# A change to a kernel

A Trainium2 kernel in Tile for eight cores. Each change is traced through the code before it is run; then its result is given, and at the end why.

## The inputs

From the reference program:

~~~python
D_MODEL = 1024
BATCH = 1
SEQ = 256
DEPTH = 4
GRID_W = 64
CTX_LEN = 256
N_MIXERS = 3
N_MLA_LAYERS = (DEPTH + 2) // 3
N_NA_LAYERS = (DEPTH + 1) // 3
N_SWA_LAYERS = DEPTH // 3
D_FF = -(-8 * D_MODEL // (3 * 256)) * 256
NORM_EPS = 1e-6
ROPE_THETA = 10000.0
NEG_INF = -1e30
Q_BLOCK = 128
MLA_HEADS = D_MODEL // 128
MLA_Q_LORA = D_MODEL // 4
MLA_KV_LORA = D_MODEL // 4
MLA_NOPE = 128
MLA_ROPE = 64
MLA_V = 128
NA_HEADS = D_MODEL // 64
NA_HEAD_DIM = 64
NA_WIN_ROWS = 8
NA_WIN_COLS = 16
SWA_HEADS = D_MODEL // 64
SWA_KV_HEADS = SWA_HEADS // 8
SWA_HEAD_DIM = 64
SWA_WINDOW = 128
SWA_BLOCK = 128
kernel_name = "hybrid_mla_na_swa_dit_trunk"
_drawn_inputs = setup_float32
def setup_float32(seed: int = 0) -> dict:
    key = jax.random.key(0)
    keys = iter(jax.random.split(key, 32))
    D = D_MODEL
    def normal(shape, std=1.0):
        return jax.random.normal(next(keys), shape, jnp.float32) * std
    def weight(shape, fan_in, gain=1.0):
        return normal(shape, gain * fan_in ** -0.5)
    def norm_gain(shape):
        return 1.0 + normal(shape, 0.05)
    return {
        "x": normal((BATCH, SEQ, D)),
        "c": normal((BATCH, D)),
        "ctx": normal((BATCH, CTX_LEN, D)),
        "c_ctx": normal((D,)),
        "w_mod": weight((DEPTH, D, 6 * D), D, 0.5),
        "b_mod": normal((DEPTH, 6 * D), 0.02),
        "g_pre_mix": norm_gain((DEPTH, D)),
        "g_post_mix": norm_gain((DEPTH, D)),
        "g_pre_ffn": norm_gain((DEPTH, D)),
        "g_post_ffn": norm_gain((DEPTH, D)),
        "w_ffn_in": weight((DEPTH, D, 2 * D_FF), D),
        "w_ffn_out": weight((DEPTH, D_FF, D), D_FF),
        "mla_w_in": weight((N_MLA_LAYERS, D, MLA_Q_LORA + MLA_KV_LORA + MLA_ROPE), D),
        "mla_g_q": norm_gain((N_MLA_LAYERS, MLA_Q_LORA)),
        "mla_w_uq": weight((N_MLA_LAYERS, MLA_Q_LORA, MLA_HEADS * (MLA_NOPE + MLA_ROPE)), MLA_Q_LORA),
        "mla_g_kv": norm_gain((N_MLA_LAYERS, MLA_KV_LORA)),
        "mla_w_ukv": weight((N_MLA_LAYERS, MLA_KV_LORA, MLA_HEADS * (MLA_NOPE + MLA_V)), MLA_KV_LORA),
        "mla_w_o": weight((N_MLA_LAYERS, MLA_HEADS * MLA_V, D), MLA_HEADS * MLA_V),
        "na_w_qkv": weight((N_NA_LAYERS, D, 3 * NA_HEADS * NA_HEAD_DIM), D),
        "na_rpb": normal((N_NA_LAYERS, NA_HEADS, 2 * NA_WIN_ROWS - 1, 2 * NA_WIN_COLS - 1), 0.1),
        "na_w_o": weight((N_NA_LAYERS, NA_HEADS * NA_HEAD_DIM, D), NA_HEADS * NA_HEAD_DIM),
        "swa_w_qkv": weight((N_SWA_LAYERS, D, (SWA_HEADS + 2 * SWA_KV_HEADS) * SWA_HEAD_DIM), D),
        "swa_sink": normal((N_SWA_LAYERS, SWA_HEADS), 0.5),
        "swa_w_o": weight((N_SWA_LAYERS, SWA_HEADS * SWA_HEAD_DIM, D), SWA_HEADS * SWA_HEAD_DIM),
    }
def setup_float32(seed=0):
    import zlib
    import numpy as np
    out = dict(_drawn_inputs(seed))
    spreads = {}
    factors = {'mla_g_q': 6.902, 'na_rpb': 8.0, 'swa_sink': 24.796}
    for name, (base, spread) in spreads.items():
        noise = np.random.default_rng([zlib.crc32(name.encode()), seed]).standard_normal(out[name].shape)
        drawn = base * np.exp(spread * noise) if base else spread * noise
        out[name] = jnp.asarray(drawn.astype(out[name].dtype))
    for name, factor in factors.items():
        out[name] = (out[name] * factor).astype(out[name].dtype)
    return out
def setup_inputs():
    return {k: jnp.asarray(v).astype(jnp.bfloat16) for k, v in setup_float32(0).items()}
~~~

## The kernel

This version passes the check below. Parts that the changes do not touch are left out, as marked.

~~~python
import numpy as np
import ml_dtypes
import concourse.bass as bass
import concourse.tile as tile
from concourse import mybir
BF = mybir.dt.bfloat16
F32 = mybir.dt.float32
AF = mybir.ActivationFunctionType
OP = mybir.AluOpType
AX = mybir.AxisListType
GROUP = [list(range(8))]
ALL = ("core_a", "core_b", "hbm")
EPS = 1e-6
NEG = -1e30
T = 32
FF = 352
def input_shard_spec():
    return {
        "x": (None, ALL, None),
        "ctx": (None, ALL, None),
        "w_ffn_out": (None, ALL, None),
        "mla_w_uq": (None, None, ALL),
        "mla_w_ukv": (None, None, ALL),
        "na_rpb": (None, ALL, None, None),
        "swa_sink": (None, ALL),
    }
def _tables():
    t = np.arange(256)
    inv = 10000.0 ** (-np.arange(16, dtype=np.float64) / 16)
    ang = np.concatenate([(t // 64)[:, None] * inv, (t % 64)[:, None] * inv], axis=-1)
    cos, sin = np.cos(ang).T, np.sin(ang).T
    c2 = np.concatenate([cos, cos], 0)
    s2 = np.concatenate([-sin, sin], 0)
    p = np.arange(128)
    ident = np.eye(128)
    ones = np.ones((128, 128))
    pdup = ((p[:, None] % 64) == (p[None, :] % 64)).astype(np.float64)
    flip = ((p[:, None] // 64 == p[None, :] // 64) & (p[:, None] % 64 == 63 - p[None, :] % 64)).astype(np.float64)
    q = p[:, None]
    k = p[None, :]
    m0 = np.where(k <= q, 0.0, NEG)
    m1 = np.where(k >= q, 0.0, NEG)
    qc = 63 - (p % 64)
    cs = np.clip(qc - 8, 0, 48)
    kc = np.arange(64)
    nam = np.where((kc[None, :] >= cs[:, None]) & (kc[None, :] < cs[:, None] + 16), 0.0, NEG)
    first = np.concatenate([ident, ones], 1)
    rest = np.concatenate(
        [pdup, flip, np.concatenate([c2, s2], 0), np.concatenate([c2, c2], 0), np.concatenate([s2, s2], 0), m0, m1, nam], 1
    )
    ctxcs = np.zeros((128, 256))
    ctxcs[0:64] = 1.0
    cspe = np.concatenate([np.concatenate([c2, s2], 0), ctxcs], 1)
    bf = lambda a: np.ascontiguousarray(a.astype(ml_dtypes.bfloat16))
    return bf(first), bf(rest), bf(cspe)
def kernel(tc, ins, outs):
    nc = tc.nc
    first_np, rest_np, cspe_np = _tables()
    first_d = nc.inline_tensor(first_np, name="tab_first")
    rest_d = nc.inline_tensor(rest_np, name="tab_rest")
    cspe_d = nc.inline_tensor(cspe_np, name="tab_cspe")
    pid = nc.sync.partition_id()
    kv = pid // 4
    nc.scalar.preload_act_table_set("natural_log_exp_and_others")
    from contextlib import ExitStack
    with ExitStack() as es:
        cst = es.enter_context(tc.sbuf_pool(name="cst", bufs=1))
        wmp = es.enter_context(tc.sbuf_pool(name="wmp", bufs=3))
        wfp = es.enter_context(tc.sbuf_pool(name="wfp", bufs=2))
        wop = es.enter_context(tc.sbuf_pool(name="wop", bufs=2))
        wap = es.enter_context(tc.sbuf_pool(name="wap", bufs=1))
        act = es.enter_context(tc.sbuf_pool(name="act", bufs=2))
        big = es.enter_context(tc.psum_pool(name="big", bufs=6))
        stp = es.enter_context(tc.psum_pool(name="stp", bufs=1))
        paced = []
        def dma(out, in_, depth=2):
            d = nc.sync.dma_start(out=out, in_=in_)
            if len(paced) >= depth:
                tc.add_manual_dep(
                    d.ins,
                    paced[-depth].ins.name,
                    mybir.DependencyInfo(mybir.DependencyClass.Sync, mybir.DependencyReason.DATA),
                    reason="pace",
                )
            paced.append(d)
        qdma = nc.scalar.dma_start
        def c_tile(shape, dt, name):
            return cst.tile(shape, dt, name=name, tag=name)
        def a_tile(shape, dt, tag, bufs=None):
            if bufs is None:
                return act.tile(shape, dt, name=tag, tag=tag)
            return act.tile(shape, dt, name=tag, tag=tag, bufs=bufs)
        def bank(dt=F32):
            return big.tile([128, 512] if dt == F32 else [128, 1024], dt, name="bank", tag="bank")
        sm0 = c_tile([16, 128], BF, "sm0")
        sm1 = c_tile([34, 128], BF, "sm1")
        sm2 = c_tile([126, 128], BF, "sm2")
        rows = lambda nm: ins[nm][:, :].rearrange("l (k p) -> (l k) p", p=128)
        qdma(out=sm0[0:8, :], in_=rows("c"))
        qdma(out=sm0[8:16, :], in_=ins["c_ctx"][:].rearrange("(k p) -> k p", p=128))
        tf = c_tile([128, 256], BF, "tf")
        qdma(out=tf[:], in_=first_d[:, :])
        dma(out=sm1[0:2, :], in_=ins["b_mod"][0, 0:2048].rearrange("(m n) -> m n", m=2)[:, bass.ds(pid * 128, 128)], depth=8)
        xin = {"c": c_tile([32, 1024], BF, "xin_c"), "x": c_tile([32, 1024], BF, "xin_x")}
        qdma(out=xin["c"][:], in_=ins["ctx"][0, :, :])
        qdma(out=sm1[2:34, :], in_=rows("g_pre_mix"))
        qdma(out=xin["x"][:], in_=ins["x"][0, :, :])
        ident, ones = tf[:, 0:128], tf[:, 128:256]
        wm0 = wmp.tile([128, 8, 2, 128], BF, name="wmod", tag="wmod")
        src0 = ins["w_mod"][0, :, :].rearrange("(k p) n -> p k n", p=128)
        for m in range(2):
            dma(out=wm0[:, :, m, :], in_=src0[:, :, bass.ds(pid * 128 + m * 1024, 128)], depth=8)
        def load_bias():
            for a, nm in enumerate(["mla_g_q", "mla_g_kv"]):
                dma(out=sm2[22 + a * 4 : 26 + a * 4, :], in_=rows(nm), depth=8)
            for a, nm in enumerate(["g_post_mix", "g_pre_ffn", "g_post_ffn"]):
                dma(out=sm2[30 + a * 32 : 62 + a * 32, :], in_=rows(nm), depth=8)
            dma(out=sm2[0:4, :], in_=ins["b_mod"][0, 2048:6144].rearrange("(r m p) -> r m p", m=4, p=128)[bass.ds(pid, 1), :, :].rearrange("r m p -> (r m) p"), depth=8)
            for l in range(1, 4):
                dma(out=sm2[l * 6 - 2 : l * 6 + 4, :], in_=ins["b_mod"][l, :].rearrange("(r m p) -> r m p", m=6, p=128)[bass.ds(pid, 1), :, :].rearrange("r m p -> (r m) p"), depth=8)
        wmod = {}
        def load_wmod(i):
            src = ins["w_mod"][i, :, :].rearrange("(k p) n -> p k n", p=128)
            wmod[i] = []
            base, wid = (2048, 256) if i == 0 else (0, 384)
            for h in range(2):
                w = wmp.tile([128, 8, wid], BF, name="wmod", tag="wmod")
                for kk in range(2):
                    dma(
                        out=w[:, kk * 4 : kk * 4 + 4, :],
                        in_=src[:, kk * 4 : kk * 4 + 4, bass.ds(pid * (2 * wid) + base + h * wid, wid)],
                        depth=4 if i == 0 else 2,
                    )
                wmod[i].append(w)
        tr = c_tile([128, 1344], BF, "tr")
        cs_own = c_tile([128, 2, T], BF, "cs_own")
        mla = []
        def load_wo(src, dp=2):
            w = wop.tile([128, 8, 1024], BF, name="wo", tag="wo")
            src = src.rearrange("(k p) n -> p k n", p=128)
            for kk in range(4):
                dma(out=w[:, kk * 2 : kk * 2 + 2, :], in_=src[:, kk * 2 : kk * 2 + 2, :], depth=dp)
            return w
        def load_mla(j):
            d = {}
            dp = 4 if j == 0 else 2
            d["win"] = wap.tile([128, 8, 576], BF, name="mwin", tag="mwin")
            wsrc = ins["mla_w_in"][j, :, :].rearrange("(k p) n -> p k n", p=128)
            for kk in range(4):
                dma(out=d["win"][:, kk * 2 : kk * 2 + 2, :], in_=wsrc[:, kk * 2 : kk * 2 + 2, :], depth=8 if j == 0 else dp)
            if j == 0:
                load_bias()
                dma(out=tr[:], in_=rest_d[:, :], depth=dp)
                dma(out=cs_own[:], in_=cspe_d[:, :].rearrange("p (s n) -> p s n", s=2)[:, :, bass.ds(pid * T, T)], depth=dp)
            d["uq"] = wap.tile([128, 2, 256], BF, name="muq", tag="muq")
            dma(out=d["uq"][:, :, 0:192], in_=ins["mla_w_uq"][j, :, :].rearrange("(k p) n -> p k n", p=128), depth=dp)
            d["ukv"] = wap.tile([128, 2, 256], BF, name="mukv", tag="mukv")
            dma(out=d["ukv"][:], in_=ins["mla_w_ukv"][j, :, :].rearrange("(k p) n -> p k n", p=128), depth=dp)
            if j == 0:
                d["wo"] = load_wo(ins["mla_w_o"][j, :, :], dp)
            d["wpe"] = wap.tile([128, 8, 128], BF, name="mwpe", tag="mwpe")
            mla.append(d)
        def derive_mla(j):
            d = mla[j]
            e = nc.vector
            e.tensor_copy(d["wpe"][:, :, 0:64], d["win"][:, :, 512:576])
            e.tensor_copy(d["wpe"][:, :, 64:96], d["win"][:, :, 544:576])
            e.tensor_copy(d["wpe"][:, :, 96:128], d["win"][:, :, 512:544])
        def derive_uq(j):
            d = mla[j]
            nc.vector.tensor_copy(d["uq"][:, :, 192:224], d["uq"][:, :, 160:192])
            nc.vector.tensor_copy(d["uq"][:, :, 224:256], d["uq"][:, :, 128:160])
        ffn = []
        def load_ffn(i):
            dp = 3 if i == 0 else 2
            w = wfp.tile([128, 8, 2, FF], BF, name="fin", tag="fin")
            src = ins["w_ffn_in"][i, :, :].rearrange("(k p) (g n) -> p k g n", p=128, g=2)
            for g in range(2):
                for kk in range(2):
                    dma(out=w[:, kk * 4 : kk * 4 + 4, g, :], in_=src[:, kk * 4 : kk * 4 + 4, g, bass.ds(pid * FF, FF)], depth=dp)
            wo = wfp.tile([128, 3, 1024], BF, name="fout", tag="fout")
            for kk in range(2):
                dma(out=wo[:, kk, :], in_=ins["w_ffn_out"][i, kk * 128 : kk * 128 + 128, :], depth=dp)
            dma(out=wo[0:96, 2, :], in_=ins["w_ffn_out"][i, 256:352, :], depth=dp)
            ffn.append((w, wo))
        load_mla(0)
        load_wmod(0)
        pdup = tr[:, 0:128]
        flip = tr[:, 128:256]
        csx = tr[:, 256:512]
        c2t = tr[:, 512:768]
        s2t = tr[:, 768:1024]
        m0, m1 = tr[:, 1024:1152], tr[:, 1152:1280]
        nam = tr[:, 1280:1344]
        csc = c_tile([128, 1], F32, "csc")
        nc.vector.memset(csc[0:64, :], 1.0)
        nc.vector.memset(csc[64:128, :], 0.0)
        epsb = c_tile([128, 1], F32, "epsb")
        nc.vector.memset(epsb[:], EPS)
        load_ffn(0)
        load_wmod(1)
        naw = c_tile([128, 8, 3, 128], BF, "naw")
        nsrc = ins["na_w_qkv"][0, :, :].rearrange("(k p) (j n) -> p k j n", p=128, j=3)
        for j in range(3):
            for kk in range(2):
                dma(out=naw[:, kk * 4 : kk * 4 + 4, j, :], in_=nsrc[:, kk * 4 : kk * 4 + 4, j, bass.ds(pid * 128, 128)])
        nawo = load_wo(ins["na_w_o"][0, :, :])
        braw = c_tile([128, 2, 2, 256], BF, "braw")
        rpb = ins["na_rpb"]
        for h in range(2):
            for qr in range(4):
                src = bass.AP(rpb[:].tensor, h * 465 + (7 - qr) * 31 - 48, [[1, 64], [31, 4], [1, 64]])
                a = qr % 2
                dma(out=braw[a * 64 : a * 64 + 64, h, qr // 2, :].rearrange("p (r c) -> p r c", r=4), in_=src)
        load_ffn(1)
        load_wmod(2)
        sww = c_tile([128, 8, 4, 128], BF, "sww")
        swv = c_tile([128, 8, 64], BF, "swv")
        ssrc = ins["swa_w_qkv"][0, :, :].rearrange("(k p) n -> p k n", p=128)
        dma(out=sww[:, :, 0, :], in_=ssrc[:, :, bass.ds(pid * 128, 128)])
        dma(out=sww[:, :, 2, 0:64], in_=ssrc[:, :, bass.ds(kv * 64 + 1024, 64)])
        dma(out=swv[:], in_=ssrc[:, :, bass.ds(kv * 64 + 1152, 64)])
        swo = load_wo(ins["swa_w_o"][0, :, :])
        sinkr = c_tile([128, 2], BF, "sinkr")
        dma(out=sinkr[:], in_=ins["swa_sink"][:, :].partition_broadcast(128) if False else bass.AP(ins["swa_sink"][:].tensor, 0, [[0, 128], [1, 2]]))
        load_ffn(2)
        load_wmod(3)
        load_mla(1)
        mla[1]["wo"] = load_wo(ins["mla_w_o"][1, :, :])
        load_ffn(3)
        bias = c_tile([128, 2, 2, 256], BF, "bias")
        sinkp = c_tile([128, 2], F32, "sinkp")
        nsink = c_tile([128, 2], F32, "nsink")
        def derive_na():
            for h in range(2):
                for qt in range(2):
                    v = lambda t: t[:, h, qt, :].rearrange("p (r c) -> p r c", r=4)
                    nc.vector.scalar_tensor_tensor(
                        out=v(bias), in0=v(braw), scalar=8.0, in1=nam.unsqueeze(1).broadcast_to([128, 4, 64]), op0=OP.mult, op1=OP.add
                    )
        def derive_swa():
# ... lines 242 to 254 left out
        ps = bank(BF)
        nc.tensor.transpose(ps[:, 0:16], sm0[:, :], ident[0:16, 0:16])
        smT0 = c_tile([128, 16], F32, "smT0")
        nc.vector.tensor_copy(smT0[:], ps[:, 0:16])
        esc = c_tile([128, 16], F32, "esc")
        nc.scalar.activation(esc[:], smT0[:], AF.Exp, scale=-1.0)
        nc.vector.tensor_scalar(out=esc[:], in0=esc[:], scalar1=1e18, scalar2=1.0, op0=OP.min, op1=OP.add)
        nc.vector.reciprocal(esc[:], esc[:])
        sc = c_tile([128, 8, 2], BF, "sc")
        nc.vector.tensor_tensor(
            out=sc[:].rearrange("p k s -> p s k"),
# ... lines 266 to 270 left out
        for n in "cx":
            res[n] = c_tile([128, 8, T], F32, f"res_{n}")
        def tokens_in(n):
            psx = bank(BF)
            for k in range(8):
                nc.tensor.transpose(psx[:, k * 32 : k * 32 + 32], xin[n][:, k * 128 : k * 128 + 128], ident[0:32, 0:32])
            nc.vector.tensor_copy(res[n][:].rearrange("p k t -> p (k t)"), psx[:, 0:256])
        smT1 = c_tile([128, 34], F32, "smT1")
        ps = bank(BF)
        nc.tensor.transpose(ps[:, 0:34], sm1[:, :], ident[0:34, 0:34])
        nc.vector.tensor_copy(smT1[:], ps[:, 0:34])
        smT2 = c_tile([128, 126], F32, "smT2")
        def small2():
            ps = bank(BF)
            nc.tensor.transpose(ps[:, 0:126], sm2[:, :], ident[0:126, 0:126])
            nc.vector.tensor_copy(smT2[:], ps[:, 0:126])
        def gain(a, i):
            c0 = 2 if a == 0 else 30 + (a - 1) * 32
            return (smT1 if a == 0 else smT2)[:, c0 + i * 8 : c0 + i * 8 + 8]
        vec = [None] * 4
        stb = stp.tile([128, 512], F32, name="st", tag="st")
        stx = {"x": stb[:, 0:256], "c": stb[:, 256:512]}
        idle = stp.tile([128, 512], F32, name="idle", tag="idle")
        def warm(us):
            for _ in range(int(us / 0.107)):
                nc.tensor.matmul(idle[:, 0:256], ident, tf[:, 0:256], start=True, stop=True)
        def mod_part(i, part, ws, bsrc, cols, nm):
            ps = bank()[:, 0 : nm * 2]
# ... lines 299 to 308 left out
            M = c_tile([128, 8, nm * 2], F32, f"mods{i}{part}")
            with tc.collective(replica_groups=GROUP, shared_outs=[M[:]], sems=1, stream="m") as cc:
                (recv,) = cc.sems
                inc = cc.remote_dma_broadcast_einops(
# ... lines 313 to 317 left out
        def mod_vecs(i, mv, which):
            g = lambda a: gain(a, i).unsqueeze(2).broadcast_to([128, 8, 2])
            V = c_tile([128, len(which), 8, 2], F32, f"vec{i}{which}")
# ... lines 321 to 329 left out
            for w, m, nm in (("A", 0, "Bm"), ("F", 3, "Bf")):
                if w in which:
                    B = c_tile([128, 8, 2], BF, f"sh{i}{w}")
# ... lines 333 to 336 left out
        def mods0a():
            M = mod_part(0, "a", lambda k, m: wm0[:, k, m, :], smT1, 0, 2)
            mod_vecs(0, lambda m: M[:].rearrange("p r (m s) -> p m r s", s=2)[:, m], "A")
        def mods0b():
            M = mod_part(0, "b", lambda k, m: wmod[0][m // 2][:, k, m % 2 * 128 : m % 2 * 128 + 128], smT2, 0, 4)
            v = M[:].rearrange("p r (m s) -> p (r m) s", s=2).rearrange("p (j k) s -> p j k s", j=4)
            mod_vecs(0, lambda m: v[:, m - 2], "GFH")
        def mods(i):
            M = mod_part(i, "", lambda k, m: wmod[i][m // 3][:, k, m % 3 * 128 : m % 3 * 128 + 128], smT2, i * 6 - 2, 6)
            v = M[:].rearrange("p r (m s) -> p (r m) s", s=2).rearrange("p (j k) s -> p j k s", j=6)
            mod_vecs(i, lambda m: v[:, m], "AGFH")
        def rstd_of(n, sq, tag):
            q = stq[n] = 1 - stq.get(n, 0)
            st = stx[n][:, q * 32 : 32 + q * 32]
            for b in range(8):
                nc.tensor.matmul(st, ones, sq[:, b, :], start=b == 0, stop=b == 7)
            lr = a_tile([128, T], F32, f"l{tag}")
            r = a_tile([128, T], BF, tag)
            nc.scalar.activation(lr[:], st, AF.Ln, scale=1.0 / 1024.0, bias=epsb[:, 0:1])
            nc.scalar.activation(r[:], lr[:], AF.Exp, scale=-0.5)
            return r
        stq = {}
        def prenorm(n, A, B, first=False):
            sq = a_tile([128, 8, T], BF, f"sq_{n}")
            nc.scalar.activation(sq[:], res[n][:], AF.Square)
            y = a_tile([128, 8, T], BF, f"y_{n}", 1)
            rb = lambda r: r[:].unsqueeze(1).broadcast_to([128, 8, T])
            if first:
                r = rstd_of(n, sq, f"r_{n}")
                nc.vector.tensor_tensor(out=y[:], in0=res[n][:], in1=rb(r), op=OP.mult)
# ... lines 367 to 376 left out
        def gather(n, src, f):
            ev = a_tile([128, 8, f], BF, f"ev_{n}", 1)
            with tc.collective(replica_groups=GROUP, shared_outs=[ev[:]], sems=1, stream=n) as cc:
                (recv,) = cc.sems
                inc = cc.remote_dma_broadcast_einops(ev[:], src, remote_sem=recv, repeat="R p f -> S p R f")
                cc.wait_inc(recv, inc, acquire=[ev[:]])
            return ev
        def exchange(n, tx):
            rx = a_tile([128, 8, 256], BF, f"rx_{n}", 1)
            with tc.collective(replica_groups=GROUP, shared_outs=[rx[:]], sems=1, stream=n) as cc:
                (recv,) = cc.sems
                inc = cc.remote_dma_broadcast_einops(rx[:], tx[:], remote_sem=recv, rearrange="R p S f -> S p R f")
                cc.wait_inc(recv, inc, acquire=[rx[:]])
            return rx
        def heads_out(n, oT, wo):
            rx = a_tile([128, 8, T], BF, f"ra_{n}", 1)
            with tc.collective(replica_groups=GROUP, shared_outs=[rx[:]], sems=1, stream=n) as cc:
                (recv,) = cc.sems
                inc = cc.remote_dma_broadcast_einops(
# ... lines 396 to 398 left out
            def mm(o, u):
                for f in range(4):
                    fb = u * 4 + f
                    for r in range(8):
                        nc.tensor.matmul(
                            o[:, f * T : f * T + T], wo[:, r, fb * 128 : fb * 128 + 128], rx[:, r, :], start=r == 0, stop=r == 7
                        )
            yield 0.1, 2.0
            return mm
        def outproj(n, kt):
            tx = a_tile([128, 8, 256], BF, f"tx_{n}", 1)
            txv = tx[:].rearrange("p s (f t) -> p f s t", f=8)
            L = len(kt)
            groups = [(0, 1), (2, 3), (4, 5), (6,), (7,)]
            banks = [None] * 5
            def mm(g, ks, f):
                if banks[g] is None:
                    banks[g] = bank()
                fb = groups[g][f]
                for i in ks:
                    w, a = kt[i]
                    nc.tensor.matmul(
                        banks[g][:, f * 256 : f * 256 + 256], w[:, fb * 128 : fb * 128 + 128], a, start=i == 0, stop=i == L - 1
                    )
# ... lines 423 to 425 left out
            for g, fbs in enumerate(groups):
                for f in range(len(fbs)):
                    mm(g, range(L - 1, L) if L > 1 and g < 2 and f == 0 else range(L), f)
                w = len(fbs)
                src = banks[g][:, 0 : w * 256].rearrange("p (f s t) -> p f s t", f=w, s=8)
                dst = txv[:, fbs[0] : fbs[0] + w]
                if g % 2 == 0:
                    nc.scalar.copy(dst, src)
                else:
                    nc.vector.tensor_copy(dst, src)
# ... lines 436 to 439 left out
            def mm(o, u):
                for r in range(8):
                    nc.tensor.matmul(o[:, 0:128], ident, rx[:, r, u * 128 : u * 128 + 128], start=r == 0, stop=r == 7)
            return mm
        def residual(n, mm, G):
# ... lines 445 to 482 left out
                else:
                    h = a_tile([128, 256], BF, f"hf{m}_{n}", 1)
                    nc.vector.tensor_tensor(out=h[0:sz, :], in0=ps, in1=gs[m][0:sz, :], op=OP.mult)
                    kt.append((wo[0:sz, m, :], h[0:sz, :]))
                yield 0.86, 0.0
            return (yield from outproj(n, kt))
        def softmax(n, S, nk, scale, sink=None):
            u = smi[0] = (smi[0] + 1) % 4
            nm = a_tile([128, 1], F32, f"nm{u}_{n}")
            nc.vector.reduce_max(nm[:], S[:, 0 : nk * 128], axis=AX.X)
            if sink is None:
                nc.vector.tensor_scalar(out=nm[:], in0=nm[:], scalar1=-scale, scalar2=None, op0=OP.mult)
            else:
                nc.vector.tensor_scalar(out=nm[:], in0=nm[:], scalar1=-scale, scalar2=nsink[:, sink : sink + 1], op0=OP.mult, op1=OP.min)
            P = a_tile([128, nk * 128], BF, f"P_{n}", 4)
            sm = a_tile([128, 1], F32, f"sm{u}_{n}")
            nc.scalar.activation(P[:, 0 : nk * 128], S[:, 0 : nk * 128], AF.Exp, scale=scale, bias=nm[:], accum_out=sm[:])
            if sink is not None:
                ek = a_tile([128, 1], F32, f"ek{u}_{n}")
                nc.scalar.activation(ek[:], nm[:], AF.Exp, bias=sinkp[:, sink : sink + 1])
                nc.vector.tensor_tensor(out=sm[:], in0=sm[:], in1=ek[:], op=OP.add)
            nc.vector.reciprocal(sm[:], sm[:])
            nc.vector.tensor_scalar(out=P[:, 0 : nk * 128], in0=P[:, 0 : nk * 128], scalar1=sm[:], scalar2=None, op0=OP.mult)
            return P
        smi = [0]
        def transP(P, nk, PT, qt, e):
            pt = bank(BF)
            for k in range(nk):
                nc.tensor.transpose(pt[:, k * 128 : k * 128 + 128], P[:, k * 128 : k * 128 + 128], ident)
            o, i_ = PT[:, 0:nk, qt * 128 : qt * 128 + 128], pt[:, 0 : nk * 128].rearrange("p (k q) -> p k q", k=nk)
            if e:
                nc.scalar.copy(o, i_)
            else:
                nc.vector.tensor_copy(o, i_)
        mk = {}
        def mla_lat(n, j, h):
            d = mla[j]
            si = "xc".index(n)
            pv = bank()[:, 0 : 5 * T].rearrange("p (m t) -> p m t", m=5)
            for m in range(5):
                for k in range(8):
                    w = d["win"][:, k, m * 128 : m * 128 + 128] if m < 4 else d["wpe"][:, k, :]
                    nc.tensor.matmul(pv[:, m, :], w, h[:, k, :], start=k == 0, stop=k == 7)
            sq = a_tile([128, 4, T], BF, f"sl_{n}")
            nc.scalar.activation(sq[:], pv[:, 0:4, :], AF.Square)
            pe = a_tile([128, T], BF, f"pe_{n}")
            nc.vector.tensor_tensor(out=pe[:], in0=pv[:, 4, :], in1=cs_own[:, si, :], op=OP.mult)
            t2 = a_tile([128, 4, T], BF, f"t2_{n}")
            for a in range(2):
                gq = smT2[:, 22 + a * 4 + j * 2 : 24 + a * 4 + j * 2].unsqueeze(2).broadcast_to([128, 2, T])
                nc.vector.tensor_tensor(out=t2[:, a * 2 : a * 2 + 2, :], in0=pv[:, a * 2 : a * 2 + 2, :], in1=gq, op=OP.mult)
            yield 1.1, 0.4
            st = stx[n][:, 64:128].rearrange("p (a t) -> p a t", a=2)
            for a in range(2):
                for b in range(2):
                    nc.tensor.matmul(st[:, a, :], ones, sq[:, a * 2 + b, :], start=b == 0, stop=b == 1)
            r = a_tile([128, 2, T], F32, f"rl_{n}")
            nc.scalar.activation(r[:], st, AF.Ln, scale=1.0 / 256.0, bias=epsb[:, 0:1])
            nc.scalar.activation(r[:], r[:], AF.Exp, scale=-0.5)
            tl = a_tile([128, 5, T], BF, f"tl_{n}")
            pd = stx[n][:, 128:160]
            nc.tensor.matmul(pd, pdup, pe[:], start=True, stop=True)
            nc.vector.tensor_copy(tl[:, 4, :], pd)
            for a in range(2):
                nc.vector.tensor_tensor(
                    out=tl[:, a * 2 : a * 2 + 2, :],
                    in0=t2[:, a * 2 : a * 2 + 2, :],
                    in1=r[:, a, :].unsqueeze(1).broadcast_to([128, 2, T]),
                    op=OP.mult,
                )
            ev = gather(n, tl[:].rearrange("p m t -> p (m t)"), 5 * T)
            yield 0.2, 3.0
            return ev
        def mla_kv(n, j, ev):
            d = mla[j]
            L = ev[:].rearrange("p r (m t) -> p m r t", m=5)
            kn = a_tile([128, 256], BF, f"kn_{n}", 1)
            kp = a_tile([128, 256], BF, f"kp_{n}", 1)
            vv = a_tile([128, 2, 128], BF, f"vv_{n}", 1)
            kvl = a_tile([128, 2, 256], BF, f"kvl_{n}", 1)
            nc.vector.tensor_copy(kvl[:].rearrange("p k (r t) -> p k r t", r=8), L[:, 2:4])
            nc.gpsimd.tensor_copy(kp[:].rearrange("p (r t) -> p r t", r=8), L[:, 4])
            ps = bank()
            for k in range(2):
                nc.tensor.matmul(ps[:, 0:256], d["ukv"][:, k, 0:128], L[:, 2 + k], start=k == 0, stop=k == 1)
            for tt in range(2):
                for k in range(2):
                    nc.tensor.matmul(
                        ps[:, 256 + tt * 128 : 384 + tt * 128],
                        kvl[:, k, tt * 128 : tt * 128 + 128],
                        d["ukv"][:, k, 128:256],
                        start=k == 0,
                        stop=k == 1,
                    )
            nc.scalar.copy(kn[:], ps[:, 0:256])
            nc.scalar.copy(vv[:].rearrange("p t v -> p (t v)"), ps[:, 256:512])
            mk[n] = (kn, kp, vv)
            yield 0.4, 0.0
        def mla_attn(n, j, ev):
            d = mla[j]
            L = ev[:].rearrange("p r (m t) -> p m r t", m=5)
            ps = bank()
            for k in range(2):
                nc.tensor.matmul(ps[:, 0:256], d["uq"][:, k, 0:128], L[:, k], start=k == 0, stop=k == 1)
            ps2 = bank()
            for k in range(2):
                nc.tensor.matmul(ps2[:, 0:256], d["uq"][:, k, 128:256], L[:, k], start=k == 0, stop=k == 1)
            qn = a_tile([128, 256], BF, f"qn_{n}", 1)
            qp = a_tile([128, 256], BF, f"qp_{n}", 1)
            nc.scalar.copy(qn[:], ps[:, 0:256])
            if n == "x":
                nc.vector.tensor_tensor(out=qp[:], in0=ps2[:, 0:256], in1=csx, op=OP.mult)
            else:
                nc.vector.tensor_scalar(out=qp[:], in0=ps2[:, 0:256], scalar1=csc[:, 0:1], scalar2=None, op0=OP.mult)
            yield 0.4, 0.0
            if not (n == "c" and False):
                yield from mla_kv(n, j, ev)
                events[("kv", n, j * 3)] = 0
# ... lines 601 to 605 left out
            PT = a_tile([128, nk, 256], BF, f"PT0_{n}", 1)
            Ps = []
            for qt in range(2):
                S = bank()
# ... lines 610 to 622 left out
            oT = a_tile([128, 256], BF, f"oT_{n}", 1)
            nc.scalar.copy(oT[:], po[:, 0:256])
            yield 0.1 * nk, 0.0
            return (yield from heads_out(n, oT, d["wo"]))
        def heads2(n, qT, kvs, vd, wo, extra=None, sinks=False):
# ... lines 628 to 630 left out
            for h in range(2):
                hp = slice(h * 64, h * 64 + 64)
                for qt in range(2):
                    S = bank()
# ... lines 635 to 644 left out
            for h in range(2):
                hp = slice(h * 64, h * 64 + 64)
                PT = a_tile([128, nk, 256], BF, f"PT{h}_{n}", 1)
# ... lines 648 to 650 left out
                for k in range(nk):
                    V = kvs[k // 2][1]
                    lhs = V[:, k % 2, h * 64 : h * 64 + 64] if vd == 128 else V[:, k % 2, :]
                    nc.tensor.matmul(po[hp, 0:256], lhs, PT[:, k, :], start=k == 0, stop=k == nk - 1)
            nc.scalar.copy(oT[:], po[:, 0:256])
            yield 0.1 * nk, 0.0
            return (yield from heads_out(n, oT, wo))
        nak = {}
        def proj(hv, w):
            ps = bank()
            for k in range(8):
                nc.tensor.matmul(ps[:, 0:256], w(k), hv[:, k], start=k == 0, stop=k == 7)
            return ps
        def flat(n, ev):
            hc = a_tile([128, 8, 256], BF, "hc", 1)
            src = ev[:].rearrange("p r (f t) -> p f r t", f=8)
            for q in range(2):
                nc.vector.tensor_copy(hc[:, q * 4 : q * 4 + 4, :].rearrange("p f (r t) -> p f r t", r=8), src[:, q * 4 : q * 4 + 4])
            return hc
        def vproj(n, hc, w, vd):
            ps = bank()
            V = a_tile([128, 2, vd], BF, f"V_{n}", 1)
            for tt in range(2):
                for k in range(8):
                    nc.tensor.matmul(
                        ps[:, tt * vd : tt * vd + vd], hc[:, k, tt * 128 : tt * 128 + 128], w(k), start=k == 0, stop=k == 7
                    )
            nc.scalar.copy(V[:].rearrange("p t v -> p (t v)"), ps[:, 0 : 2 * vd])
            return V
        def na_block(n, ev):
# ... lines 681 to 683 left out
            for j in (1, 0):
# ... lines 685 to 688 left out
                else:
                    nc.scalar.copy(t[:], ps[:, 0:256])
                qk[j] = t
                yield 0.86, 0.0
            V = vproj(n, hc, lambda k: naw[:, k, 2, :], 128)
# ... lines 694 to 696 left out
            if n == "x":
                yield "need", ("kv", "c", 1)
                kvs = [nak["c"], nak["x"]]
                extra = lambda i, h, qt: [(0, 256, (flip, bias[:, h, qt, :]) if i == 1 else None)]
            else:
                kvs, extra = [nak["c"]], None
            return (yield from heads2(n, qk[0], kvs, 128, nawo, extra))
        swk = {}
        def swa_block(n, ev):
# ... lines 706 to 708 left out
            for j in (1, 0):
                t = a_tile([128, 256], BF, f"qk{j}_{n}", 1)
                ps = proj(hv, lambda k: sww[:, k, j * 2, :])
                if n == "c":
                    if j:
                        nc.vector.tensor_copy(t[:], ps[:, 0:256])
                    else:
                        nc.scalar.copy(t[:], ps[:, 0:256])
                else:
                    for k in range(8):
                        nc.tensor.matmul(ps[:, 256:512], sww[:, k, j * 2 + 1, :], hv[:, k], start=k == 0, stop=k == 7)
                    ta = a_tile([128, 256], F32, "ropa", 1)
                    tb = a_tile([128, 256], F32, "ropb", 1)
                    nc.vector.tensor_tensor(out=ta[:], in0=ps[:, 0:256], in1=c2t, op=OP.mult)
                    nc.vector.tensor_tensor(out=tb[:], in0=ps[:, 256:512], in1=s2t, op=OP.mult)
                    nc.vector.tensor_tensor(out=t[:], in0=ta[:], in1=tb[:], op=OP.add)
                qk[j] = t
                yield 0.86 if n == "c" else 1.7, 0.0
            V = vproj(n, hc, lambda k: swv[:, k, :], 64)
# ... lines 728 to 730 left out
            if n == "x":
                yield "need", ("kv", "c", 2)
                kvs = [swk["c"], swk["x"]]
                def extra(i, h, qt):
                    if i == 0:
                        return [(0, 256, None)]
                    if qt == 0:
                        return [(0, 128, None), (128, 256, (ident, m0))]
                    return [(0, 128, (ident, m1)), (128, 256, None)]
            else:
                kvs, extra = [swk["c"]], None
            return (yield from heads2(n, qk[0], kvs, 64, swo, extra, sinks=True))
        events = {}
        def mix_in(n, i):
            yield "need", ("mods", i)
            h = yield from prenorm(n, lambda: vec[i][n]["Am"], lambda: vec[i][n]["Bm"], first=i == 0)
            if i in (0, 3):
                yield 0.25, 1.5
                return (yield from mla_lat(n, i // 3, h))
            ev = gather(n, h[:].rearrange("p f t -> p (f t)"), 256)
            if n == "c" and i == 2:
                with tc.issue_after(mark[1].ins):
                    derive_swa()
            yield 0.25, 3.9
            return ev
        def mix(n, i, ev):
            if i in (0, 3):
                return mla_attn(n, i // 3, ev)
            return na_block(n, ev) if i == 1 else swa_block(n, ev)
        def layer(n, i, ev):
            rx = yield from mix(n, i, ev)
            yield "need", ("gates", i)
            yield from residual(n, rx, vec[i][n]["Gm"])
            h = yield from prenorm(n, lambda: vec[i][n]["Af"], lambda: vec[i][n]["Bf"])
            ev = gather(n, h[:].rearrange("p f t -> p (f t)"), 256)
            yield 0.25, 3.9
            if n == "c":
                events[("ffn", i)] = 0
            rx = yield from ffn_block(n, i, ev)
            yield from residual(n, rx, vec[i][n]["Gf"])
            with tc.issue_after(mark[0].ins):
                if n == "x" and i == 0:
                    derive_na()
                elif n == "x" and i == 1:
                    derive_mla(1)
                    derive_uq(1)
        def stream(n):
            if n == "x":
                yield 0.0, 1.5
            tokens_in(n)
            yield 0.2, 0.5
            for i in range(4):
                ev = yield from mix_in(n, i)
                if n == "c" and i == 3:
                    yield from mla_kv(n, 1, ev)
                    events[("kv", n, 3)] = 0
                    return
                yield from layer(n, i, ev)
        mark = [None, None]
        def side():
            yield 0.0, 0.1
            mods0a()
            events["mods0a"] = events[("mods", 0)] = 0
            derive_mla(0)
            yield 0.5, 1.5
            small2()
            yield 0.1, 6.0
            derive_uq(0)
            yield 0.0, 4.0
            mods0b()
            events[("gates", 0)] = 0
            yield 0.8, 1.0
            for i in range(1, 4):
                yield "need", ("ffn", i - 1)
                yield 0.0, 3.0
                mods(i)
                events[("mods", i)] = events[("gates", i)] = 0
                yield 1.3, 0.0
        def merge(gens, order):
            clock = 0.0
            ready = {n: 0.0 for n in gens}
            block = {n: None for n in gens}
            while gens:
                for n in gens:
                    if block[n] is not None and block[n] in events:
                        ready[n] = max(ready[n], events[block[n]])
                        block[n] = None
                live = [n for n in order if n in gens and block[n] is None]
                now = [n for n in live if ready[n] <= clock]
                n = now[0] if now else min(live, key=lambda q: ready[q])
                if ready[n] - clock > 0.4 and clock > 5.0:
                    warm((ready[n] - clock) * 0.7)
                clock = max(clock, ready[n])
                try:
                    a, b = next(gens[n])
                except StopIteration:
                    del gens[n]
                    continue
                if a == "need":
                    block[n] = b
                    continue
                clock += a * 1.22
                ready[n] = clock + b
                for k in events:
                    if events[k] == 0:
                        events[k] = clock
        with tc.manual_schedule(engines={mybir.EngineType.PE}):
            merge({"m": side(), "c": stream("c"), "x": stream("x")}, "mcx")
        rb = a_tile([128, 8, T], BF, "rb")
        nc.vector.tensor_copy(rb[:], res["x"][:])
        pz = bank(BF)
        for fb in range(8):
            q, b = fb // 2, fb % 2
            nc.tensor.transpose(pz[q * 32 : q * 32 + 32, b * 128 : b * 128 + 128], rb[:, fb, :], ident, tile_position=(0, q * 32))
        ot = a_tile([128, 256], BF, "ot")
        nc.vector.tensor_copy(ot[:], pz[:, 0:256])
# ... lines 847 to 851 left out
~~~

## The check

Each version is built for the chip and then run in the instruction-level simulator with its race detector on. The run must end, and the outputs must be finite and agree with the reference within bounds. A version can fail by a data race, a semaphore race, a deadlock, NaN or inf, wrong values, a read of memory that it has not written, or a refusal by the build. The simulator fills memory that was never written with NaN and refuses most reads of bytes that still belong to an earlier tile. Tile gives a tile its slot at its first write; tiles of one tag take their slots in the order in which the code first writes them, while other ready work may be reordered; a deadlock over slots is found when the kernel is built.

## Change 1, to the kernel above

~~~diff
--- before.py
+++ after.py
@@ -44,9 +44,9 @@
     cs = np.clip(qc - 8, 0, 48)
     kc = np.arange(64)
     nam = np.where((kc[None, :] >= cs[:, None]) & (kc[None, :] < cs[:, None] + 16), 0.0, NEG)
-    first = np.concatenate([ident, ones], 1)
+    first = np.concatenate([ident, ones, pdup], 1)
     rest = np.concatenate(
-        [pdup, flip, np.concatenate([c2, s2], 0), np.concatenate([c2, c2], 0), np.concatenate([s2, s2], 0), m0, m1, nam], 1
+        [flip, np.concatenate([c2, s2], 0), np.concatenate([c2, c2], 0), np.concatenate([s2, s2], 0), m0, m1, nam], 1
     )
     ctxcs = np.zeros((128, 256))
     ctxcs[0:64] = 1.0
@@ -98,14 +98,14 @@
         rows = lambda nm: ins[nm][:, :].rearrange("l (k p) -> (l k) p", p=128)
         qdma(out=sm0[0:8, :], in_=rows("c"))
         qdma(out=sm0[8:16, :], in_=ins["c_ctx"][:].rearrange("(k p) -> k p", p=128))
-        tf = c_tile([128, 256], BF, "tf")
+        tf = c_tile([128, 384], BF, "tf")
         qdma(out=tf[:], in_=first_d[:, :])
         dma(out=sm1[0:2, :], in_=ins["b_mod"][0, 0:2048].rearrange("(m n) -> m n", m=2)[:, bass.ds(pid * 128, 128)], depth=8)
         xin = {"c": c_tile([32, 1024], BF, "xin_c"), "x": c_tile([32, 1024], BF, "xin_x")}
         qdma(out=xin["c"][:], in_=ins["ctx"][0, :, :])
         qdma(out=sm1[2:34, :], in_=rows("g_pre_mix"))
         qdma(out=xin["x"][:], in_=ins["x"][0, :, :])
-        ident, ones = tf[:, 0:128], tf[:, 128:256]
+        ident, ones, pdup = tf[:, 0:128], tf[:, 128:256], tf[:, 256:384]
         wm0 = wmp.tile([128, 8, 2, 128], BF, name="wmod", tag="wmod")
         src0 = ins["w_mod"][0, :, :].rearrange("(k p) n -> p k n", p=128)
         for m in range(2):
@@ -132,7 +132,7 @@
                         depth=4 if i == 0 else 2,
                     )
                 wmod[i].append(w)
-        tr = c_tile([128, 1344], BF, "tr")
+        tr = c_tile([128, 1216], BF, "tr")
         cs_own = c_tile([128, 2, T], BF, "cs_own")
         mla = []
         def load_wo(src, dp=2):
@@ -147,25 +147,25 @@
             d["win"] = wap.tile([128, 8, 576], BF, name="mwin", tag="mwin")
             wsrc = ins["mla_w_in"][j, :, :].rearrange("(k p) n -> p k n", p=128)
             for kk in range(4):
-                dma(out=d["win"][:, kk * 2 : kk * 2 + 2, :], in_=wsrc[:, kk * 2 : kk * 2 + 2, :], depth=8 if j == 0 else dp)
+                dma(out=d["win"][:, kk * 2 : kk * 2 + 2, :], in_=wsrc[:, kk * 2 : kk * 2 + 2, :], depth=3 if j == 0 else dp)
             if j == 0:
                 load_bias()
-                dma(out=tr[:], in_=rest_d[:, :], depth=dp)
-                dma(out=cs_own[:], in_=cspe_d[:, :].rearrange("p (s n) -> p s n", s=2)[:, :, bass.ds(pid * T, T)], depth=dp)
+                dma(out=cs_own[:], in_=cspe_d[:, :].rearrange("p (s n) -> p s n", s=2)[:, :, bass.ds(pid * T, T)], depth=8)
             d["uq"] = wap.tile([128, 2, 256], BF, name="muq", tag="muq")
             dma(out=d["uq"][:, :, 0:192], in_=ins["mla_w_uq"][j, :, :].rearrange("(k p) n -> p k n", p=128), depth=dp)
             d["ukv"] = wap.tile([128, 2, 256], BF, name="mukv", tag="mukv")
             dma(out=d["ukv"][:], in_=ins["mla_w_ukv"][j, :, :].rearrange("(k p) n -> p k n", p=128), depth=dp)
             if j == 0:
+                dma(out=tr[:], in_=rest_d[:, :], depth=dp)
                 d["wo"] = load_wo(ins["mla_w_o"][j, :, :], dp)
             d["wpe"] = wap.tile([128, 8, 128], BF, name="mwpe", tag="mwpe")
             mla.append(d)
         def derive_mla(j):
             d = mla[j]
-            e = nc.vector
-            e.tensor_copy(d["wpe"][:, :, 0:64], d["win"][:, :, 512:576])
-            e.tensor_copy(d["wpe"][:, :, 64:96], d["win"][:, :, 544:576])
-            e.tensor_copy(d["wpe"][:, :, 96:128], d["win"][:, :, 512:544])
+            cp = nc.vector.tensor_copy if j else nc.scalar.copy
+            cp(d["wpe"][:, :, 0:64], d["win"][:, :, 512:576])
+            cp(d["wpe"][:, :, 64:96], d["win"][:, :, 544:576])
+            cp(d["wpe"][:, :, 96:128], d["win"][:, :, 512:544])
         def derive_uq(j):
             d = mla[j]
             nc.vector.tensor_copy(d["uq"][:, :, 192:224], d["uq"][:, :, 160:192])
@@ -185,13 +185,12 @@
             ffn.append((w, wo))
         load_mla(0)
         load_wmod(0)
-        pdup = tr[:, 0:128]
-        flip = tr[:, 128:256]
-        csx = tr[:, 256:512]
-        c2t = tr[:, 512:768]
-        s2t = tr[:, 768:1024]
-        m0, m1 = tr[:, 1024:1152], tr[:, 1152:1280]
-        nam = tr[:, 1280:1344]
+        flip = tr[:, 0:128]
+        csx = tr[:, 128:384]
+        c2t = tr[:, 384:640]
+        s2t = tr[:, 640:896]
+        m0, m1 = tr[:, 896:1024], tr[:, 1024:1152]
+        nam = tr[:, 1152:1216]
         csc = c_tile([128, 1], F32, "csc")
         nc.vector.memset(csc[0:64, :], 1.0)
         nc.vector.memset(csc[64:128, :], 0.0)
@@ -523,6 +522,8 @@
                 for k in range(8):
                     w = d["win"][:, k, m * 128 : m * 128 + 128] if m < 4 else d["wpe"][:, k, :]
                     nc.tensor.matmul(pv[:, m, :], w, h[:, k, :], start=k == 0, stop=k == 7)
+            if n == "c" and j == 0:
+                small2()
             sq = a_tile([128, 4, T], BF, f"sl_{n}")
             nc.scalar.activation(sq[:], pv[:, 0:4, :], AF.Square)
             pe = a_tile([128, T], BF, f"pe_{n}")
@@ -544,13 +545,16 @@
             nc.tensor.matmul(pd, pdup, pe[:], start=True, stop=True)
             nc.vector.tensor_copy(tl[:, 4, :], pd)
             for a in range(2):
-                nc.vector.tensor_tensor(
+                tm = nc.vector.tensor_tensor(
                     out=tl[:, a * 2 : a * 2 + 2, :],
                     in0=t2[:, a * 2 : a * 2 + 2, :],
                     in1=r[:, a, :].unsqueeze(1).broadcast_to([128, 2, T]),
                     op=OP.mult,
                 )
             ev = gather(n, tl[:].rearrange("p m t -> p (m t)"), 5 * T)
+            if n == "c" and j == 0:
+                with tc.issue_after(tm.ins):
+                    derive_uq(0)
             yield 0.2, 3.0
             return ev
         def mla_kv(n, j, ev):
@@ -771,12 +775,12 @@
             with tc.issue_after(mark[0].ins):
                 if n == "x" and i == 0:
                     derive_na()
-                elif n == "x" and i == 1:
+                elif n == "c" and i == 1:
                     derive_mla(1)
                     derive_uq(1)
         def stream(n):
             if n == "x":
-                yield 0.0, 1.5
+                yield 0.0, 1.0
             tokens_in(n)
             yield 0.2, 0.5
             for i in range(4):
@@ -792,11 +796,7 @@
             mods0a()
             events["mods0a"] = events[("mods", 0)] = 0
             derive_mla(0)
-            yield 0.5, 1.5
-            small2()
-            yield 0.1, 6.0
-            derive_uq(0)
-            yield 0.0, 4.0
+            yield 0.5, 13.0
             mods0b()
             events[("gates", 0)] = 0
             yield 0.8, 1.0
~~~

### Trace

1. Hunks in diff order, no judgement.
 - `_tables`: `pdup` moves from `rest` to `first`.
 - `tf` grows from 256 to 384 columns, and `pdup` becomes `tf[:, 256:384]`.
 - `tr` shrinks from 1344 to 1216 columns.
 - `load_mla`: `win` pacing for j=0 goes from 8 to 3. The `tr` load moves behind `ukv`, and `cs_own` gets depth 8.
 - `derive_mla`: copies go to ScalarE for j=0 and stay on VectorE for j=1.
 - Views of `tr` are renumbered, and the old `pdup` line goes.
 - `mla_lat`: `small2()` is called after the projections for c, j=0. `derive_uq(0)` comes after the gather, under `tc.issue_after(tm.ins)`.
 - `layer`: `derive_mla(1)` and `derive_uq(1)` move from x, i=1 to c, i=1.
 - `stream`: the x delay goes from 1.5 to 1.0.
 - `side`: `small2`, `derive_uq(0)` and their yields go; one delay of 13.0 stands before `mods0b`.

2. Tables. `first` is 128+128+128 = 384 columns, equal to `tf`. `rest` is flip 128, c2/s2 256, c2/c2 256, s2/s2 256, m0 128, m1 128, nam 64 = 1216, equal to `tr`. The views run flip 0:128, csx 128:384, c2t 384:640, s2t 640:896, m0 896:1024, m1 1024:1152, nam 1152:1216, in the order of `rest`. In `_tables`, `pdup` is computed above `first`. `warm` reads `tf[:, 0:256]`, still written. Per partition, `tf` gains 256 bytes and `tr` loses 256, so space is level. `pdup` is used only inside `mla_lat`, after its new assignment; `qdma(out=tf[:], ...)` writes it.

3. Pacing. Does a smaller depth close a cycle among DMAs? Each manual edge points from a new DMA to an earlier one in `paced`. At `win[0]` the list holds `sm1` and two `wm0` halves, so depth 3 names `sm1`. All edges point backwards on one issuing queue, so none can cycle. Data order does not lean on them: each destination is a tile whose readers Tile makes wait. `tr` has its first readers in `mla_attn` (`csx`) and later, all traced after its load.

4. `derive_mla(0)` on ScalarE. `cp(d["wpe"][:, :, 0:64], d["win"][:, :, 512:576])` is a bf16 SBUF-to-SBUF copy, legal on that engine; the Trainium skill's page "ScalarE: Activation LUTs" names a plain copy among its operations and says copy is in every table set, so the preloaded set serves. The three writes cover 0:64, 64:96 and 96:128, all 128 columns. They wait for the `win` DMAs, which wait for no ACT work except possibly older queue entries, so ACT's in-order queue cannot be blocked for ever there.

5. Who writes `smT2` before its first read? The readers are `gq` in `mla_lat`, `mod_part` in `mods0b`, and `gain` for a above 0. The writer is now traced only in c's first `mla_lat` step. Trace order follows `merge`.
 - Trip 1: m yields (0.0, 0.1).
 - Trip 2: c runs `tokens_in`; clock 0.244, c ready 0.744.
 - Trip 3: m runs `mods0a` and `derive_mla(0)`; clock 0.854, m ready 13.854, event ("mods", 0) = 0.854.
 - Then c blocks on the need, is unblocked at 0.854 and enters `prenorm`; x yields (0.0, 1.0) at this clock or later.

6. Could x reach `mla_lat` first? x starts behind by its 1.0 delay and its token step of 0.244+0.5. Afterwards both follow the same generators; `prenorm` is partly left out, and its printed signature treats the streams alike. c precedes x in `"mcx"`, and when neither is ready the smaller `ready` is taken. If c's step k ran earlier, its ready time is earlier, so c's step k+1 is also chosen first. c therefore traces `small2()` before x traces its `gq`.

7. Could `mods0b` at 13.854 come before `small2`? c starts `prenorm` near 0.854, then has 0.305+1.5 before `mla_lat`. Only the unseen prenorm yields stand between, and interleaved x token work adds about 0.244 per step. Reaching 13.854 would need about 11 units inside one normalisation; the original side schedule put `derive_uq(0)` at roughly 8.5, ahead of c's `mla_attn`, which fits a short prenorm. The seen margin is wide, though the yields themselves are left out. `mods0a` came before `small2` already in the old code; with `which="A"` it reads `smT1`, not `smT2`.

8. The bank inside `mla_lat`. `pv` holds one `bank` slot while `small2` takes another, before `t2` releases `pv`. Could six slots run out? `gq` needs `smT2`, and `smT2` needs only a second slot and the `sm2` DMAs. Other banks in this phase (tokens, `mods0a`) are released by evacuation that needs no later PE work. The `big` pool has six slots, plus `st` and `idle`: eight banks. The transpose writes its own bank, away from `pv`, so ScalarE's read of `pv` cannot share a bank with it.

9. `sm2` contents: rows 0:4, then l*6-2 for l=1..3 giving 4:22, then 22:30 and 30:126. All 126 rows are loaded before `small2` in the trace, and no row load was removed.

10. `derive_uq(0)`. It reads uq columns 128:192 and writes 192:256. The reader is `d["uq"][:, k, 128:256]` in `mla_attn`. c's call is traced before its own `mla_attn`, and x's `mla_attn` follows x's later `mla_lat`. `tm` is the a=1 VectorE instruction, so `tm.ins` exists and the edge lies on the copies' engine. The gather does not depend on the copies.

11. `derive_mla(1)` at c, i=1. Is it before every use, and can it lock a slot? c's `mla_lat` for layer 3 is later in the same generator. x's is behind x's `"need", ("kv", "c", 2)`, so behind c's layer 1. `mark[0]` is assigned in unseen lines, but `with tc.issue_after(mark[0].ins)` already ran at every layer end, c included.
 The DMA chain: `mwin` for j=1 stands on the sync queue behind `load_wmod(3)`. The `wmod` slots are wm0 s0, wmod0 s1 and s2, wmod1 s0 and s1, wmod2 s2 and s0, wmod3 s1 and s2. wmod3's second half thus waits for `mods(2)` matmuls.

12. Does `mods(2)` wait for `derive_mla(1)`? It needs ("ffn", 1), set before c's layer 1 FFN, its weights and a bank; none reads `wpe`, `uq` or `win` of j=1. c's own layer 2 needs ("mods", 2), so on PE `mods(2)` stands ahead of any consumer of the derived weights. `muq` for j=1 waits for x's layer 0 attention, and `load_ffn(2)` for x's layer 0 FFN; neither depends on these copies. The graph has no back edge, and a scheduler that places the copies only once their DMA is placed cannot put them in front of that chain.

13. Delayed `mods0b`. Both streams wait at `"need", ("gates", 0)`, and m stays live with a finite ready time, so `live` is not empty. wmod1's second half waits for `mods0b`, but the layer 0 mixing weights, including `tr` and `wo`, are queued earlier. PE work ahead of `mods0b` therefore needs nothing behind it.

14. Weighing. No fault survived. The riskiest new access is the read of `smT2` by x's `gq` and by `mods0b`; it is closed by c's precedence in `"mcx"` and by `yield 0.5, 13.0`. The remaining doubt lies in unseen prenorm yields and the moved layer 3 derivation. The forecast is that the version passes.

Verdict before the run: it passes the check (chance of passing: 86 in 100).

### Result

The version passed the check.

## Why change 1 passed

A near version read memory that it had not written, or went out of bounds:

~~~text
concourse.bass_interp.WorkerFailure: Worker process crashed during simulation: 1 (exit code 1), 2 (exit code 1), 3 (exit code 1), 4 (exit code 1), 5 (exit code 1), 6 (exit code 1), 7 (exit code 1), 8 (exit code 1)
Worker 1 raised RuntimeError: Attempt to read data for sbuf tensor mwpe_263 (id: 46) accessed memory that's potentially conflicting with
- mwpe_164 (line 161, id: 19)
(The other workers' errors are in this exception's `raised`, and on stderr.)
~~~

From that version to this one:

~~~diff
--- before.py
+++ after.py
@@ -546,5 +546,5 @@
             nc.vector.tensor_copy(tl[:, 4, :], pd)
             for a in range(2):
-                nc.vector.tensor_tensor(
+                tm = nc.vector.tensor_tensor(
                     out=tl[:, a * 2 : a * 2 + 2, :],
                     in0=t2[:, a * 2 : a * 2 + 2, :],
@@ -554,5 +554,6 @@
             ev = gather(n, tl[:].rearrange("p m t -> p (m t)"), 5 * T)
             if n == "c" and j == 0:
-                derive_uq(0)
+                with tc.issue_after(tm.ins):
+                    derive_uq(0)
             yield 0.2, 3.0
             return ev
@@ -775,10 +776,10 @@
                 if n == "x" and i == 0:
                     derive_na()
-                elif n == "x" and i == 1:
+                elif n == "c" and i == 1:
                     derive_mla(1)
                     derive_uq(1)
         def stream(n):
             if n == "x":
-                yield 0.0, 4.5
+                yield 0.0, 1.0
             tokens_in(n)
             yield 0.2, 0.5
~~~

The easiest break was the first write of layer 3's `wpe`. `mwpe` sits in `wap` with `bufs=1`, so that tile reuses the bytes of layer 0's, and `derive_mla(1)` is its only writer.

Stream c reads it in `mla_lat` at i=3 through `d["wpe"][:, k, :]`. `elif n == "c" and i == 1:` puts the write earlier in the same generator as that read, whatever `merge` does. Stream x cannot reach layer 3 before `"need", ("kv", "c", 2)`, an event whose setter is not printed but which by name belongs to c's layer 2.

The near version wrote at the end of x's layer 1 and delayed x by 4.5. No printed `need` ties c to x's progress, so c could be traced into layer 3 first. Its message says a read of `mwpe_263` met bytes still held by `mwpe_164`. The message does not name the reader, but the code does: x's own read follows x's own write, so it must be c's. The deciding rule, from code and message, is that a traced read before the first write takes no dependency.

In the older passing kernel `elif n == "x" and i == 1:` held only through the stream timing, with a delay of 1.5.

On a chip. No chip run of this version is shown, and a pass in the simulator leaves that open.

The trace in hindsight. The forecast was right. Step 11 decided it: "later in the same generator" is the real closure, though step 14 ranked `smT2` as riskiest; the near run points at `wpe`.

Step 7's "which fits a short prenorm" is no support: `derive_uq(0)`, at 8.476 at the earliest, having to precede c's `mla_attn` bounds c from below and says nothing for a short prenorm. The margin to 13.854 stayed resting on unseen yields.

Step 5's list of readers leaves out `mod_part` in `mods(1)` to `mods(3)`, which `side` traces after `mods0b`. Step 12 guessed at the scheduler placing the copies. Step 11 examined `wmod` slots and not the single `mwpe` slot, whose layer 0 readers include x. Step 11's x ordering rests on the unprinted setter of `("kv", "c", 2)`.

The pass settles, for the build and the simulator, the doubts over `smT2` order, the derivation's placement and slot deadlock.

To carry over. When two interleaved generators share a derived tile in a one-slot tag, check that its write is traced before every generator's read by program order or an event, and not by a delay in the interleaving.
